# A change to a kernel

A Trainium2 kernel in Tile. Each change is traced through the code before it is run; then its result is given, and at the end why.

## The inputs

From the reference program:

~~~python
D_MODEL = 1024
BATCH = 1
SEQ = 1024
DEPTH = 1
DEC_BATCH = 8
DEC_SEQ = 8
PAST_LEN = 4096
PAGE_SIZE = 128
HEAD_DIM = 64
ATTN_W = D_MODEL // 2
CONV_W = D_MODEL // 4
POOL_W = D_MODEL - ATTN_W - CONV_W
MIX_W = ATTN_W + CONV_W + POOL_W
N_Q_HEADS = ATTN_W // HEAD_DIM
N_KV_HEADS = 2
Q_PER_KV = N_Q_HEADS // N_KV_HEADS
KV_W = N_KV_HEADS * HEAD_DIM
N_BRANCH = 3
CONV_HEADS = CONV_W // HEAD_DIM
CONV_K = 3
CONV_BUF = CONV_K - 1
POOL_WINDOWS = (2, 4, 8, 16)
POOL_GROUPS = len(POOL_WINDOWS)
POOL_GW = POOL_W // POOL_GROUPS
POOL_BUF = max(POOL_WINDOWS) - 1
CMP_BLOCK = 32
CMP_STRIDE = 16
SLC_BLOCK = 64
N_SLC = 16
WINDOW = 512
SLC_QBLOCK = 64
WIN_QBLOCK = 128
FFN_HIDDEN = -(-(8 * D_MODEL) // (3 * 256)) * 256
IN_WIDTHS = (ATTN_W,) + (KV_W,) * 6 + (N_Q_HEADS * N_BRANCH,) + (CONV_W,) * 3 + (POOL_W,)
IN_W = sum(IN_WIDTHS)
IN_SPLITS = tuple(np.cumsum(IN_WIDTHS)[:-1].tolist())
EPS = 1e-6
NEG = -1e30
FORCE = 1e4
ATTN_SCALE = HEAD_DIM ** -0.5
~~~

The reference program's inputs, by name, type and shape:

~~~text
x_prompt: float32 [1, 1024, 1024]
x_sample: float32 [8, 8, 1024]
cache_nsa_kv: float32 [1, 320, 128, 4, 2, 64]
state_win_kv: float32 [1, 8, 512, 2, 2, 64]
state_conv: float32 [1, 8, 2, 256]
state_pool: float32 [1, 8, 15, 256]
page_table: int32 [8, 32]
c_prompt: float32 [1, 1024]
c_sample: float32 [8, 1024]
norm_mix: float32 [1, 1024]
norm_ffn: float32 [1, 1024]
w_ada: float32 [1, 1024, 6144]
b_ada: float32 [1, 6144]
w_in: float32 [1, 1024, 2328]
w_out: float32 [1, 1024, 1024]
q_norm: float32 [1, 64]
k_norm: float32 [1, 3, 64]
cmp_pe: float32 [1, 2, 32, 64]
cmp_w1: float32 [1, 2, 2048, 64]
cmp_w2: float32 [1, 2, 64, 64]
conv_w: float32 [1, 3, 256]
conv_bias: float32 [1, 256]
pool_w: float32 [1, 4, 64, 64]
pool_scale: float32 [1, 256]
w_up: float32 [1, 1024, 5632]
w_down: float32 [1, 2816, 1024]
~~~

## The kernel

This version passes the check below. Parts that the changes do not touch are left out, as marked.

~~~python
from contextlib import ExitStack
import concourse.bass as bass
import concourse.tile as tile
from concourse import mybir
from concourse._compat import with_exitstack
F32 = mybir.dt.float32
F32R = mybir.dt.float32r
BF16 = mybir.dt.bfloat16
I32 = mybir.dt.int32
AF = mybir.ActivationFunctionType
OP = mybir.AluOpType
AX = mybir.AxisListType
PSUM = bass.MemoryType.PSUM
DRAM = bass.MemoryType.DRAM
P = 128
D = 1024
KT = D // P
SEQ = 1024
# ... lines 19 to 23 left out
HALF = 272
# ... lines 25 to 57 left out
class Kernel:
# ... lines 59 to 72 left out
    def run(self, *tasks):
        for prio, gen in tasks:
            self.spawn(prio, gen)
        while self.tasks:
            now = self.t["pe"]
            task = min((x for x in self.tasks if x[1] + MARGIN <= now), key=lambda x: x[0](), default=None)
            if task is None:
                task = min(self.tasks, key=lambda x: x[1])
                self.t["pe"] = max(now, task[1])
            try:
                task[1] = next(task[2]) or 0.0
            except StopIteration:
                self.tasks.remove(task)
# ... lines 86 to 93 left out
    def take(self, tag):
        f = self.free[tag]
        f.remove(min(f))
        return self.bank(tag)
# ... lines 98 to 129 left out
    def evac(self, out, in_, n, ready=None):
        r = self.t["pe"] if ready is None else ready
        if max(self.t["act"], r) + 0.06 + n * 0.00083 <= max(self.t["dve"], r) + 0.07 + n * 0.00104:
            self.nc.scalar.activation(out, in_, AF.Copy)
# ... lines 134 to 142 left out
    def split(self, hi, lo, src, n, ready=0.0, eng="dve"):
        self.last_hi = self.nc.scalar.activation(hi, src, AF.Copy)
        r = self.use("act", 0.09 + n * 0.00084, ready)
        return self.combine(lo, src, hi.bitcast(F32), OP.subtract, n, r, eng)
    def bank(self, tag="b"):
        return self.ps.tile([P, 512], F32, name="bank", tag=tag, bufs=self.tags[tag])
# ... lines 149 to 157 left out
    def constants(self):
# ... lines 159 to 167 left out
        nc.sync.dma_start(self.pt, i["ptab"])
        self.load = load
        ident = c.tile([P, P], F32, name="ident")
        nc.gpsimd.memset(ident, 0.0)
        nc.gpsimd.affine_select(out=ident, in_=ident, compare_op=OP.not_equal, fill=1.0, base=0,
                                pattern=[[-1, P]], channel_multiplier=1)
        self.ident = ident
        self.mean_d = c.tile([P, P], F32, name="mean_d")
        nc.vector.memset(self.mean_d, 1.0 / D)
        self.mean_h = c.tile([P, P], F32, name="mean_h")
        nc.vector.memset(self.mean_h, 0.0)
        nc.vector.memset(self.mean_h[0:64, 0:64], 1.0 / 64)
        nc.vector.memset(self.mean_h[64:128, 64:128], 1.0 / 64)
        self.eps = c.tile([P, 1], F32, name="eps")
        nc.vector.memset(self.eps, EPS)
        self.kgain = load("kgain", [P, 3])
        self.pe = load("peT", [P, 2, KT, 2])
        self.w2 = load("w2", [P, 64])
    def constants2(self):
        nc, c, load = self.nc, self.c, self.load
        self.bada = load("bada", [P, 6, KT])
        self.norm1 = load("norm1", [P, KT])
# ... lines 190 to 206 stand in the diff
            for k, wd in enumerate((2, 4, 8, 16)):
                h = slice(64 * (k % 2), 64 * (k % 2) + 64)
                nc.vector.tensor_scalar(pm[h, k // 2], pc[h], float(wd), None, op0=OP.min)
            nc.vector.reciprocal(self.pcnt, pm)
    def masks(self, c):
        nc = self.nc
        with self.pool("ctmp") as tp:
            z = tp.tile([P, P], F32, name="z")
            nc.gpsimd.memset(z, 0.0)
            def mask(out, n, pattern, base, cm, op):
                m = tp.tile([P, P], F32, name="m", bufs=3)
                nc.gpsimd.affine_select(out=m[:, :n], in_=z[:, :n], compare_op=op, fill=NEG, base=base,
                                        pattern=pattern, channel_multiplier=cm)
                nc.vector.tensor_copy(out, m[:, :n])
            self.m_slc = c.tile([P, SEQ], BF16, name="m_slc")
            nc.gpsimd.memset(self.m_slc, 0.0)
            mask(self.m_slc[:, SEQ - P:], P, [[-1, P]], 0, 1, OP.is_ge)
            self.m_edge = c.tile([P, 5 * P], BF16, name="m_edge")
            nc.gpsimd.memset(self.m_edge, 0.0)
            mask(self.m_edge[:, :P], P, [[1, P]], 0, -1, OP.is_gt)
            nc.vector.tensor_copy(self.m_edge[:, 4 * P:], self.m_slc[:, SEQ - P:])
            self.m_cmp = c.tile([P, 63], BF16, name="m_cmp")
# ... lines 229 to 234 left out
    def constants3(self, c):
        nc = self.nc
        tp = c
        ti = tp.tile([P, 1], I32, name="ti")
        nc.gpsimd.iota(ti, pattern=[[0, 1]], base=0, channel_multiplier=1)
        t7 = tp.tile([P, 1], I32, name="t7")
        nc.vector.tensor_scalar(t7, ti, 7, None, op0=OP.bitwise_and)
        tv = tp.tile([P, 1], F32, name="tv")
        nc.vector.tensor_copy(tv, t7)
        di = tp.tile([P, P], I32, name="di")
        nc.gpsimd.iota(di, pattern=[[1, P]], base=P, channel_multiplier=-1)
        d7 = tp.tile([P, P], I32, name="d7")
        nc.vector.tensor_scalar(d7, di, 7, None, op0=OP.bitwise_and)
        eq = tp.tile([P, P], F32, name="eq")
# ... lines 249 to 254 left out
        a = tp.tile([P, 4, 64], F32, name="a")
# ... lines 256 to 258 left out
        ge = tp.tile([P, 4, 64], F32, name="ge")
        nc.vector.tensor_scalar(ge, a, 0.0, None, op0=OP.is_ge)
        ok = tp.tile([P, 4, 64], F32, name="ok")
# ... lines 262 to 264 left out
        w = tp.tile([P, 8], F32, name="w")
# ... lines 266 to 270 left out
        si = tp.tile([P, 4, 2, 8, 8], F32, name="si")
# ... lines 272 to 276 left out
        hi = tp.tile([P, 8], F32, name="hi")
        for b2 in range(2):
            nc.gpsimd.iota(hi[64 * b2:64 * b2 + 64], pattern=[[-8, 8]], base=0, channel_multiplier=1,
                           allow_small_or_imprecise_dtypes=True)
        hg = tp.tile([P, 8], F32, name="hg")
        nc.vector.tensor_scalar(hg, hi, 0.0, None, op0=OP.is_ge)
        self.hind = c.tile([P, 8], F32, name="hind")
        nc.vector.scalar_tensor_tensor(self.hind, hi, 7.0, hg, op0=OP.is_le, op1=OP.mult)
    def square_sum(self, pool, ss, x, k, n, ready, width=384, eng="dve"):
        nc = self.nc
        sq = ss if k == 0 else pool.tile([P, width], F32, name="n_t", bufs=3)
        nc.scalar.activation(sq[:, :n], x, AF.Square)
        r = self.use("act", 0.09 + n * 0.00084, ready, table="silu")
        if k:
            r = self.combine(ss[:, :n], ss[:, :n], sq[:, :n], OP.add, n, r, eng)
        return r + 0.1
    def ordered(self, eng, f):
        with self.tc.issue_after(self.order[eng].ins) if eng in self.order else ExitStack():
            self.order[eng] = f()
        return self.order[eng]
    def front(self, h, np_, ap, tp):
        nc, i = self.nc, self.i
        self.order = {}
        A = lambda *a, **k: self.ordered("act", lambda: nc.scalar.activation(*a, **k))
        V = lambda name, *a, **k: self.ordered("dve", lambda: getattr(nc.vector, name)(*a, **k))
        M = lambda *a: self.ordered("pe", lambda: self.mm(*a))
        X = lambda dst, src: self.ordered("sp", lambda: nc.sync.dma_start(dst, src))
        ct = ap.tile([P, KT, 32], F32, name="ct")
        nc.scalar.dma_start(ct, i["cT"])
        self.sc = self.c.tile([P, KT, 32], F32, name="sc")
# ... lines 307 to 313 stand in the diff
        work = lambda: np_.tile([P, 384], F32, name="n_t", bufs=2)
        size = [384, 384, SEQ - CHUNKS[2][0]]
        def x_load(c):
            c0, n = CHUNKS[c]
            X(x[c], i["xT"][:, :, c0:c0 + n])
        def ada_load(y):
            wada[y] = []
            for g in range(4):
                t = ap.tile([P, 2, 256], F32, name="wada", bufs=12)
                X(t, i["wada"][(4 if y < 4 else 0) + g, :, y % 4 * 2:y % 4 * 2 + 2, :])
                wada[y].append(t)
        def token_load(y):
            raw.append(self.stream_tile().rearrange("p a b -> p (a b)")[:, 0:1120].rearrange("p (k m) -> p k m", k=4))
            X(raw[y], i["wtok"][:, y * 4:y * 4 + 4])
        def ada(y, acc):
            for k in range(2):
                for g in range(4):
                    M(acc[32 * g:32 * g + 32, 0:256], self.sc[:, y % 4 * 2 + k, :], wada[y][g][:, k, :],
                      y % 4 + k == 0, y % 4 + k == 4)
            del wada[y]
        def ada_rows(acc):
            t = ap.tile([P, 256], F32, name="ada_s")
            A(t, acc[:, 0:256], AF.Copy)
            return t
        def ada_turn(t, r):
            tr = self.bank()
            for j in range(2):
                self.ordered("pe", lambda: self.tr(tr[:, j * P:(j + 1) * P], t[:, j * P:(j + 1) * P]))
            for j in range(2):
                V("tensor_tensor", self.mod[:, r].rearrange("p (g j) b -> p j g b", j=2)[:, j],
                  tr[:, j * P:(j + 1) * P].rearrange("p (g m) -> p g m", m=32)[:, :, 0:9],
                  self.bada[:, r].rearrange("p (g j) -> p j g", j=2)[:, j][:, :, None].to_broadcast([P, 4, 9]), op=OP.add)
        def square(c, k):
            n = CHUNKS[c][1]
            t = ss if k == 0 else work()[:, :n]
            A(t[:, :n], x[c][:, k, :n], AF.Square)
            if k:
                V("tensor_tensor", ss[:, :n], ss[:, :n], t, op=OP.add)
        def hi(c, k):
            A(h[c][0][:, k, :size[c]], x[c][:, k, :size[c]], AF.Copy)
        def lo(c, k):
            V("tensor_tensor", h[c][1][:, k, :size[c]], x[c][:, k, :size[c]], h[c][0][:, k, :size[c]].bitcast(F32),
              op=OP.subtract)
        def starts(c):
            return 0, P, CHUNKS[c][1] - P
        def sums(c):
            m = self.bank()
            for q, a in enumerate(starts(c)):
                M(m[:, q:q + 1], ss[:, a:a + P], self.mean_d[:, 0:1], True, True)
            A(rt[c], m[:, 0:3], AF.Sqrt, bias=self.eps[:, 0:1])
            V("reciprocal", rt[c], rt[c])
            b = self.pair384(1)
            V("tensor_copy", b.rearrange("p (q m) -> p q m", q=3), rt[c][:, :, None].to_broadcast([P, 3, P]))
            return b
        def spread(c, b):
            n = CHUNKS[c][1]
            m = self.bank()
            for q, a in enumerate(starts(c)):
                z = slice(starts(c)[q - 1] + P - a if q else 0, P)
                M(m[:, a + z.start:a + P], b[z, q * P:q * P + P], self.ident[z, z], True, True)
            rs[c] = self.pair384(2 + c % 2)
            A(rs[c][:, :n], m[:, :n], AF.Copy)
        def scaled(c, k):
            n = size[c]
            V("scalar_tensor_tensor", x[c][:, k, :n], x[c][:, k, :n], s[:, k, 0:1], rs[c][:, :n], op0=OP.mult, op1=OP.mult)
        def hi2(c, k):
            A(h[c][0][:, k, :size[c]], x[c][:, k, :size[c]], AF.Identity, bias=sh[:, k, 0:1])
        def lo2(c, k):
            V("scalar_tensor_tensor", h[c][1][:, k, :size[c]], x[c][:, k, :size[c]], sh[:, k, 0:1],
              h[c][0][:, k, :size[c]].bitcast(F32), op0=OP.add, op1=OP.subtract)
        w = [tp.tile([P, KT, 280], F32R, name="wt_" + z) for z in ("hi", "lo")]
        def token(j, ks=range(KT), acc=None):
            acc = self.bank() if acc is None else acc
            c, a = j // 3, j % 3 * P
            for k in ks:
                for u, v in ((0, 0), (0, 1), (1, 0)):
                    M(acc[:, :280], h[c][u][:, k, a:a + P], w[v][:, k], k == u == v == 0, k == KT - 1 and u == 1)
            return acc
# ... lines 392 to 398 stand in the diff
        x_load(0)
        for y in range(3):
            ada_load(y)
        ss = self.pair384(0)
        for k in range(KT):
            square(0, k)
            hi(0, k)
            lo(0, k)
        acc = self.bank()
        ada(0, acc)
        ada_load(3)
        token_load(0)
        token_load(1)
        x_load(1)
        ada(1, acc)
        x_load(2)
        ada_load(4)
        ada(2, acc)
        b = sums(0)
        ada(3, acc)
        t = ada_rows(acc)
# ... lines 420 to 493 stand in the diff
        for d, a, n in ((self.vt, 0, 256), (self.gates, 256, 24)):
# ... lines 495 to 504 stand in the diff
        self.table = "sigmoid"
    def compress_setup(self, pool):
        nc = self.nc
        self.w1 = self.stream_tile()
        w1 = self.w1.rearrange("p a (b m) -> p (a b) m", m=P)
        self.w1 = w1
        with self.tc.issue_after(self.order["sp"].ins):
            nc.sync.dma_start(w1, self.i["w1"].rearrange("p v k m -> p (v k) m"))
            for x in range(2):
                self.compress_load(x)
        yield self.use("dma", 2.9, self.t["pe"]) + 2.5
        acc = yield from self.bank_of("b")
        with self.tc.issue_after(self.tok_last.ins):
            for kv in range(2):
                for k in range(KT):
                    self.mm(acc[:, 2 * kv:2 * kv + 2], w1[:, kv * KT + k, :], self.pe[:, kv, k, :], k == 0, k == KT - 1)
        pa = pool.tile([P, 4], F32, name="pe_a")
        nc.vector.tensor_copy(pa, acc[:, 0:4])
        self.give("b", self.use("dve", 0.1, self.t["pe"]))
        self.pec = self.c.tile([P, 1], F32, name="pec")
        pv = pool.tile([P, 1], F32, name="pe_v")
# ... lines 526 to 582 left out
    def compress_evac(self, uv, vt, pre, half, n=16):
# ... lines 584 to 586 left out
        for g in range(2):
            vg = vt.rearrange("p g (n c) -> p g n c", c=8)[:, g, dst]
            nc.scalar.activation(vg[0:64], src[64:128, 0, g], AF.Copy)
            nc.scalar.activation(vg[64:128], src[0:64, 1, g], AF.Copy)
# ... lines 591 to 599 left out
        raw = self.stream_tile()
# ... lines 601 to 619 left out
    def compress_post(self, pool, b, vt, pre, r, w=256):
# ... lines 621 to 642 left out
        nc.scalar.activation(ko, o[0][:, 0:w], AF.Copy)
# ... lines 644 to 671 left out
    def weights(self, pool, srcs, bufs=2, raw_bufs=2, lo_eng="dve"):
# ... lines 673 to 681 left out
        def split():
            i = st["s"]
            if i < len(srcs):
# ... lines 685 to 687 left out
                hi = pool.tile([P, D], F32R, name="w_hi", bufs=bufs)
                lo = pool.tile([P, D], F32R, name="w_lo", bufs=bufs)
                r = self.split(hi, lo, t, D, at, lo_eng)
                v = lambda a: a.rearrange("p (k m) -> p k m", m=P)
                st["hl"][i] = (v(hi), v(lo), r)
# ... lines 693 to 700 left out
    def project(self, w, h, ch, n, acc=None, ks=range(KT)):
        acc = self.bank() if acc is None else acc
# ... lines 703 to 706 left out
    def head_norm(self, pool, out, acc, n, gain, tag="b", done=None):
# ... lines 708 to 724 left out
    def conv_steps(self, pool, j):
# ... lines 726 to 732 left out
        r = lambda a, np_, n: a[:, np_:n].rearrange("p (b t) -> p b t", t=NT)
        def cg(ch, acc):
            c0, n = CHUNKS[ch]
            cgs[ch] = pool.tile([P, 384], F32, name="cgs", bufs=3)
            nc.scalar.activation(cgs[ch][:, :n], acc, AF.Copy)
            self.use("act", 0.09 + n * 0.00084, self.t["pe"])
        def ch_(ch, acc):
            c0, n = CHUNKS[ch]
            np_ = min(n, SEQ - c0)
            nc.vector.tensor_tensor(u[:, 2 + c0:2 + c0 + np_], acc[:, :np_], cgs[ch][:, :np_], op=OP.mult)
            y = ys[ch] = pool.tile([P, 384], F32, name="cy", bufs=3)
            parts = [(y[:, :np_], lambda k: u[:, c0 + k:c0 + k + np_])]
            if np_ < n:
                nc.vector.tensor_tensor(us[:, :, 2:], r(acc, np_, n), r(cgs[ch], np_, n), op=OP.mult)
                parts.append((r(y, np_, n), lambda k: us[:, :, k:k + NT]))
# ... lines 748 to 761 left out
    def pooling_steps(self, pool, j):
# ... lines 763 to 774 left out
        def step(ch, acc):
            c0, n = CHUNKS[ch]
            np_ = min(n, SEQ - c0)
            nc.scalar.activation(e[:, 15 + c0:15 + c0 + np_], acc[:, :np_], AF.Copy)
            if np_ < n:
                nc.scalar.activation(es[:, :, 15:], acc[:, np_:n].rearrange("p (b t) -> p b t", t=NT), AF.Copy)
# ... lines 781 to 783 left out
        def finish(r):
# ... lines 785 to 788 left out
            def double(dst, src, sh, rows):
                nc.vector.tensor_tensor(dst[rows, sh:], src[rows, sh:], src[rows, :E - sh], op=OP.add)
                nc.vector.tensor_copy(dst[rows, :sh], src[rows, :sh])
# ... lines 792 to 801 left out
            for g, sg in enumerate((s, s2)):
# ... lines 803 to 805 left out
                nc.vector.tensor_tensor(f[r_], sg[r_, 15:31], self.pcnt[r_, j], op=OP.mult)
                nc.vector.tensor_tensor(f[r_], f[r_], e[r_, 15:31], op=OP.subtract)
                nc.vector.scalar_tensor_tensor(e[r_, 15:], sg[r_, 15:], iw, e[r_, 15:], op0=OP.mult, op1=OP.subtract)
                nc.vector.tensor_copy(e[r_, 15:31], f[r_])
            yield self.use("dve", 4.0) + 0.3
            for c0, n in CHUNKS:
                m = self.bank()
                np_ = min(n, SEQ - c0)
                self.mm(m[:, :np_], pw, e[:, 15 + c0:15 + c0 + np_], True, True)
                if np_ < n:
                    self.mm(m[:, np_:n], pw, es[:, :, 15:], True, True)
                y = pool.tile([P, 384], F32, name="py")
                nc.scalar.activation(y[:, :n], m[:, :n], AF.Copy, scale=self.poolsc[:, j:j + 1])
                self.use("act", 0.22 + n * 0.001, self.t["pe"])
                nc.scalar.dma_start(self.mix_d[:, 6 + j, c0:c0 + n], y[:, :n])
            self.pooled += 1
        return step
    def input_projection(self, h):
        nc = self.nc
        zp_ = self.pool("zout", "left")
        zp = zp_.__enter__()
        self.vt = zp.tile([P, 9, 256], F32, name="vt_")
# ... lines 828 to 838 stand in the diff
        yield from self.hold(lambda: self.ahead)
        hn_, hn, pp_ = self.ahead
        zq_ = self.pool("zq", "left")
        self.q = zq_.__enter__().tile([P, 4, T], F32, name="q")
        self.zout = (zq_, zp_)
        order = ["kc", "vc", "cg0", "ch0", "bg0", "cg1", "ch1", "bg1", "p0", "ks", "p1", "kw", "q0", "q1", "q2", "q3"]
        self.ada2 = self.pool("ada2", "left")
        self.ada_pool = self.ada2.__enter__()
        with self.pool("z", "left") as z:
            load, split, get = self.weights(z, [self.i["win"][ORDER.index(n)] for n in order], raw_bufs=2, bufs=2)
            def tiles(names, step):
                for nm in names:
                    w = get()
                    load()
                    for ch, (c0, n) in enumerate(CHUNKS):
                        yield max(w[2], max(self.h_at[ch]))
                        if nm in PINNED:
                            heads = self.heads
                            acc = self.project(w, h, ch, n, None, range(KT // 2))
                            yield from self.hold(lambda: self.heads > heads)
                            with self.tc.issue_after(self.last_mean.ins):
                                self.project(w, h, ch, n, acc, range(KT // 2, KT))
# ... lines 861 to 866 left out
            def kcv(nm, ch, acc, c0, n):
                self.evac(self.kcv[:, nm == "vc", c0:c0 + n], acc, n)
            def qk(nm, ch, acc, c0, n):
                if nm[0] == "q":
                    out, gain, done = self.q[:, int(nm[1]), c0:c0 + n], self.qgain[:, 0:1], None
                else:
                    j = int(nm == "kw")
                    out, gain = self.ksw[:, j, c0:c0 + n], self.kgain[:, 1 + j:2 + j]
                    done = lambda: nc.gpsimd.dma_start(self.o["kskwT"][:, j, c0:c0 + n], out)
                self.spawn(0, self.head_norm(hn, out, acc, n, gain, done=done))
            load()
            load()
            split()
            self.spawn(0.5, self.late_ada())
            yield from tiles(["kc", "vc"], kcv)
            yield from self.hold(lambda: self.formed == 1)
            pp_.__exit__(None, None, None)
            nc.gpsimd.dma_start(self.o["kcvcT"], self.kcv)
            z0 = self.z_steps
            self.spawn(lambda: 0.9 if self.octets <= PACE * (self.z_steps - z0) else 1.5, self.compress_more())
            with self.pool("conv") as cv:
                for j in range(2):
# ... lines 889 to 894 stand in the diff
                    step = self.pooling_steps(pl, j)
                    yield from tiles(["p" + str(j)], lambda nm, ch, acc, c0, n: step(ch, acc))
                    yield from tiles(names, qk)
                    yield from self.hold(lambda: self.pooled > j)
            with self.pool("pre") as pp:
                self.spawn(0.6, self.more_ahead(pp))
                yield from tiles(["q0", "q1", "q2", "q3"], qk)
                yield from self.hold(lambda: self.formed == 3)
            yield from self.hold(lambda: self.prompt_at and self.heads == 18 and 5 in self.ada_at)
            hn_.__exit__(None, None, None)
        self.ada2.__exit__(None, None, None)
    def first_ahead(self):
        yield from self.hold(lambda: self.front_done)
        hn_, pp_ = self.pool("hn"), self.pool("pre")
        self.ahead = hn_, hn_.__enter__(), pp_
        yield from self.up_weights_ahead(pp_.__enter__(), 0)
    def more_ahead(self, pool):
        for j in range(1, AHEAD_W):
            yield from self.up_weights_ahead(pool, j)
    def up_weights_ahead(self, pool, j):
        nc = self.nc
        raw = pool.tile([P, 2, D], F32, name="p_raw")
# ... lines 917 to 935 left out
    def late_ada(self):
# ... lines 937 to 950 left out
        for i, (r, k) in enumerate(steps):
# ... lines 952 to 962 left out
            for h in range(2):
# ... lines 964 to 971 left out
                for j in range(2):
                    for x in range(2):
                        v = tr[:, j * P + 64 * x:j * P + 64 * x + 64].rearrange("p (q m) -> p q m", m=32)
                        nc.vector.tensor_tensor(mod[:, h, j, x], v[:, :, 0:9],
                                                bada[:, h, j, x][:, :, None].to_broadcast([P, 2, 9]), op=OP.add)
                self.give(tag, self.use("dve", 0.8, self.t["pe"]))
            if r == 4:
                nc.vector.scalar_tensor_tensor(self.s2, self.mod[:, 4], 1.0,
                                               self.norm2[:, :, None].to_broadcast([P, KT, 9]), op0=OP.add, op1=OP.mult)
# ... lines 981 to 990 left out
        self.acc = None
# ... lines 992 to 1002 left out
    def scores(self, pool, u, j, half, br):
# ... lines 1004 to 1009 left out
        if br == "slc":
            kj, off = 0, (0 if j < 7 else 64)
            seg = [(1, 64 - off, ns)] + ([(0, 0, nc_)] if j < 7 else [])
            lo, hi, mask, m0 = off, 64 + ns, self.m_slc, SEQ - ns - 64
        else:
            kj, off = 1, 64 + w0
            seg = [(2, 0, nw)] + ([(0, nw, nc_)] if j == 7 else [])
            lo, hi = 64 + w0, 64 + ns
            mask, m0 = (self.m_edge, -64 - w0) if j >= 4 else (self.m_slc, SEQ - ns - 64)
        cut = [lo, hi] if hi - lo <= 512 else [lo, lo + (hi - lo + 127) // 128 * 64, hi]
# ... lines 1020 to 1030 left out
        Pt = pool.tile([P, 4, SEQ], F32, name="P", bufs=2)
        ready = 0.0
        K = self.K[kj]
        for hl in range(2):
# ... lines 1035 to 1037 left out
            for x, (pieces, parts) in enumerate(banks):
# ... lines 1039 to 1045 left out
                for g in range(2):
                    t[g] = self.t["pe"] + 0.1
                    for (y, col, p0, n, mk) in parts:
                        z = x if y == 0 else 0
                        self.last_evac = nc.vector.tensor_tensor_reduce(out=Pt[:, 2 * g + hl, col:col + n], in0=S[g][:, p0:p0 + n], in1=mk,
                                                       scale=-1.0, scalar=3e38, op0=OP.add, op1=OP.min,
# ... lines 1052 to 1057 left out
            for y, (b, col, n) in enumerate(seg):
                sy = st[:, :, y]
                for g in range(2):
                    Ps = Pt[:, 2 * g + hl, col:col + n]
                    nc.scalar.activation(Ps, Ps, AF.Exp, scale=-1.0, bias=sy[:, g, 0:1], accum_out=sy[:, g, 1:2])
                    ta = self.use("act", 0.14 + n * 0.00042, t[g] + 0.1, table="exp")
                nc.vector.reciprocal(sy[:, :, 2:3], sy[:, :, 1:2])
                if b == 0 and j == 0:
                    nc.vector.tensor_tensor(sy[:, :, 2:3], sy[:, :, 2:3], self.rowok[:, :, None].to_broadcast([P, 2, 1]), op=OP.mult)
                gate = self.gates[:, j].rearrange("p (g c) -> p g c", g=2)[:, :, 3 * r + b:3 * r + b + 1]
# ... lines 1068 to 1078 left out
    def values(self, pool, u, j, half, br, Pt, seg, ready):
# ... lines 1080 to 1094 left out
        A = self.acc
        q = []
        last = tiles[-1][0]
        def pv():
            pt, _, some = q.pop(0)
            self.together([lambda x=x, n=n, v=v, col=col, g=g: self.mm(
                A[64 * g:64 * g + 64, 0:256], v[g], pt[:n, x, 2 * g:2 * g + 2],
# ... lines 1102 to 1133 left out
        if br == "win":
            o = pool.tile([P, 2, P], F32, name="mo", bufs=2)
            nc.scalar.activation(o, A[:, 0:256].rearrange("p (r q) -> p r q", r=2), AF.Copy)
# ... lines 1137 to 1153 left out
    def sample_select(self, pool, p, st):
        nc = self.nc
        part = pool.tile([P, 12, P], F32, name="part", bufs=2)
        nm = pool.tile([P, 12], F32, name="nm", bufs=2)
        den = pool.tile([P, 12], F32, name="den", bufs=2)
        st.update(part=part, nm=nm, den=den)
# ... lines 1160 to 1179 left out
        for j, x in enumerate((8, 10)):
            nc.vector.tensor_tensor_reduce(out=sn[:, j], in0=S2[:, 64 * j:64 * j + 64], in1=self.m_new[:, p],
                                           scale=-1.0, scalar=3e38, op0=OP.add, op1=OP.min, accum_out=nm[:, x:x + 1])
        for j, x in enumerate((8, 10)):
            nc.scalar.activation(sn[:, j], sn[:, j], AF.Exp, scale=-1.0, bias=nm[:, x:x + 1], accum_out=den[:, x:x + 1])
# ... lines 1185 to 1195 left out
        self.mm(g[:, 0:24], self.sel[:, p], self.gates[:, 8], True, True)
# ... lines 1197 to 1201 left out
        nc.vector.tensor_tensor(ga, g[:, 0:24].rearrange("p (h b) -> p b h", b=3),
                                self.hind[:, None, :].to_broadcast([P, 3, 8]), op=OP.mult)
# ... lines 1204 to 1223 left out
        nc.scalar.activation(ct[:, 0:2], tr[:, 0:256].rearrange("p (h c) -> p h c", h=2), AF.Copy)
        nc.scalar.activation(ct[64:128, 2:4], tr[0:64, 256:512].rearrange("p (h c) -> p h c", h=2), AF.Copy)
# ... lines 1226 to 1234 left out
        nc.scalar.activation(part[:, 11], o[:, 0:P], AF.Copy)
# ... lines 1236 to 1241 left out
        nc.vector.tensor_copy(part[:, 8:11:2], o[:, 0:256].rearrange("p (h c) -> p h c", h=2))
# ... lines 1243 to 1267 left out
    def sample_attention(self, pool):
# ... lines 1269 to 1276 left out
        for u in range(36):
# ... lines 1278 to 1292 left out
            if x < 8:
                i1 = st["bias"][:, 8 * x:8 * x + 8][:, :, None].to_broadcast([P, 8, 64])
                nc.vector.tensor_tensor_reduce(out=v(e), in0=v(S[:, 0:512]), in1=i1, scale=-1.0, scalar=3e38,
                                               op0=OP.add, op1=OP.min, accum_out=st["nm"][:, nx:nx + 1])
            else:
                nc.vector.tensor_tensor_reduce(out=e, in0=S[:, 0:512], in1=self.m_win, scale=-1.0, scalar=3e38,
# ... lines 1299 to 1301 left out
            nc.scalar.activation(e, e, AF.Exp, scale=-1.0, bias=st["nm"][:, nx:nx + 1],
# ... lines 1303 to 1306 left out
    def sample_values(self, pool, u, st, kv, e, nx, ready, src):
# ... lines 1308 to 1320 left out
        self.give("a", self.evac(st["part"][:, nx], o[:, 0:P], P))
# ... lines 1322 to 1327 left out
    def sample_combine(self, pool, st, p):
        nc = self.nc
        nm, den, part, gr = st["nm"], st["den"], st["part"], st["gr"]
# ... lines 1331 to 1336 left out
        for x, (a, b) in enumerate(br):
            nc.scalar.activation(w[:, a:b], nm[:, a:b], AF.Exp, scale=-1.0, bias=ds_[:, x:x + 1])
# ... lines 1339 to 1346 left out
        nc.vector.tensor_scalar(o, part[:, 11], gr[:, 0:1], None, op0=OP.mult)
        for c in range(11) if p < 3 else (8, 10, 0, 1, 2, 3, 4, 5, 6, 7, 9):
            nc.vector.scalar_tensor_tensor(o, part[:, c], w[:, c:c + 1], o, op0=OP.mult, op1=OP.add)
# ... lines 1350 to 1397 left out
    def residual(self, out, acc, m, c0, n, gate, x, pool):
        nc = self.nc
        np_ = min(n, SEQ - c0)
        nc.vector.scalar_tensor_tensor(out[:, :np_], acc[:, :np_], gate[:, m, 0:1], x[:, :np_], op0=OP.mult, op1=OP.add)
        if np_ < n:
            r = lambda a: a[:, np_:n].rearrange("p (b t) -> p b t", t=NT)
            tmp = pool.tile([P, NB, NT], F32, name="r_t", bufs=2)
            nc.vector.tensor_tensor(tmp, r(acc), gate[:, m, 1:9][:, :, None].to_broadcast([P, NB, NT]), op=OP.mult)
            nc.vector.tensor_tensor(r(out), r(x), tmp, op=OP.add)
        return self.use("dve", 0.13 + np_ * 0.00104 + (0.27 if np_ < n else 0), self.t["pe"] + 0.1)
# ... lines 1408 to 1417 left out
    def piece(self, pool, src, ready, eng="dve", names=("w_hi", "w_lo"), bufs=9):
        hi = pool.tile([P, 512], F32R, name=names[0], bufs=bufs)
        lo = pool.tile([P, 512], F32R, name=names[1], bufs=bufs)
        v = (lambda a: a) if len(src.shape) == 2 else self.halves
        r = self.split(v(hi), v(lo), src, 512, ready, eng)
        return hi, lo, r
# ... lines 1424 to 1427 left out
    def output_projection(self, wp, pool, nt, x1, opened):
# ... lines 1429 to 1434 left out
        raw, ws, mx, parts = [], [], self.mix0, {}
# ... lines 1436 to 1452 left out
        def mix(n=1):
            for _ in range(n):
                c, k0, t, at = mx.pop(0)
                with self.tc.issue_after(self.w_hi.ins) if c else ExitStack():
                    for k in range(2):
                        hi = pool.tile([P, HALF], F32R, name="mh", bufs=17)
                        lo = pool.tile([P, HALF], F32R, name="ml", bufs=17)
                        r = self.split(hi, lo, t[:, k], HALF, at)
                        parts[c, k0 + k] = (hi, lo, r)
# ... lines 1462 to 1478 left out
        for cs in groups:
            ss = {c: nt.tile([P, HALF], F32, name="n_ss", bufs=2) for c in cs}
            for m in range(KT):
                w = ws.pop(0)
                load()
                for c in cs:
                    yield max(w[0][2], parts[c, 0][2])
                    acc = self.bank()
# ... lines 1487 to 1494 left out
                    if c == 0 and m == 2:
                        with self.tc.issue_after(done.ins):
                            self.sample_store(3, self.bank(), self.co, self.smo)
# ... lines 1498 to 1509 left out
    def late_norm(self, nt, ch, x1, ss, ready):
        nc = self.nc
        c0, n = QUARTERS[ch]
        np_ = min(n, SEQ - c0)
# ... lines 1514 to 1516 left out
        self.mm(m[:, :n], self.mean_d, ss, True, True)
# ... lines 1518 to 1523 left out
        s, sh = self.s2, self.mod[:, 3]
        for x in range(KT):
# ... lines 1526 to 1529 left out
            if np_ < n:
                v = t[:, np_:n].rearrange("p (b t) -> p b t", t=NT)
                nc.vector.tensor_tensor(v, v, s[:, k, 1:9][:, :, None].to_broadcast([P, NB, NT]), op=OP.mult)
                nc.vector.tensor_tensor(v, v, sh[:, k, 1:9][:, :, None].to_broadcast([P, NB, NT]), op=OP.add)
                r = self.use("dve", 0.3)
            nc.scalar.activation(t[:, :np_], t[:, :np_], AF.Identity, scale=s[:, k, 0:1], bias=sh[:, k, 0:1])
# ... lines 1536 to 1539 left out
    def operands(self, pool, nt, p, i, x1, H):
        if p:
            hi, lo = [pool.tile([P, 7, HALF], F32R, name=f"b_{x}{i}") for x in ("hi", "lo")]
            hi, lo = [[a[:, y] for y in range(7)] for a in (hi, lo)]
        else:
            if i == 0:
                self.first = [[pool.tile([P, 4, HALF], F32R, name=f"b_{x}{y}") for x in ("hi", "lo")] for y in range(7)]
            hi, lo = [[self.first[y][x][:, i] for y in range(7)] for x in range(2)]
# ... lines 1548 to 1551 left out
        src = {4: (B21, B11, OP.subtract), 5: (B22,), 2: (B11,), 1: (B11, B22, OP.add), 3: (B12, B22, OP.subtract),
               7: (B21, B22, OP.add), 6: (B11, B12, OP.add)}
        H[p, i] = (hi, lo)
        for y, x in enumerate(PRODUCTS):
# ... lines 1556 to 1559 left out
            self.op_at[p] = self.split(hi[y], lo[y], t, HALF, r)
# ... lines 1561 to 1563 left out
    def up_operands(self, ra, rb):
        A11, A12 = ra[:, 0:512], ra[:, 512:1024]
        A21, A22 = rb[:, 0:512], rb[:, 512:1024]
        return {4: (A22,), 5: (A11, A12, OP.add), 2: (A21, A22, OP.add), 1: (A11, A22, OP.add), 3: (A11,),
                7: (A12, A22, OP.subtract), 6: (A21, A11, OP.subtract)}
# ... lines 1569 to 1589 left out
    def up(self, fp, j, p, W, H, step):
        nc = self.nc
        bank = {}
        g = self.pair(0 if (j, p) == (0, 1) else p + 2 * (j % 2 == 0))
        t1 = lambda name: fp.tile([P, HALF], F32, name=name, bufs=1)
        for y, x in enumerate(PRODUCTS):
            key = {4: "b", 5: "c", 2: "b", 1: "a", 3: "c", 7: "a", 6: "c"}[x]
            first = key not in bank
            yield max(W[y][2], self.op_at[p] if y == 0 else 0.0)
            if first:
                bank[key] = self.bank()
            acc = bank[key][:, :HALF]
# ... lines 1602 to 1605 left out
            b = bank["b"][:, :HALF]
            r = self.t["pe"]
            dve = lambda o, s, z, op: nc.vector.tensor_tensor(o, s, z, op=op)
            if x == 4:
                m4 = t1("f_m")
                nc.scalar.activation(m4, acc, AF.Copy)
                self.use("act", 0.32, r)
            elif x == 5:
                w5 = m4
                dve(w5, m4, acc, OP.subtract)
# ... lines 1616 to 1620 left out
            elif x == 3:
# ... lines 1622 to 1624 left out
                dve(v, v, b, OP.subtract)
# ... lines 1626 to 1641 left out
    def down_operands(self, pool, j, p, g, r):
# ... lines 1643 to 1648 left out
        def form(x, a, b):
            u, v = {5: ("A", 0), 6: ("A", 1), 7: ("C", 0), 4: ("C", 1)}[x]
# ... lines 1651 to 1653 left out
            self.combine(T[x], a, T[b] if isinstance(b, int) else b, OP.subtract, HALF, r, "pool")
# ... lines 1655 to 1667 left out
        self.forming += [lambda f=f, v=v: f(*v) for f, v in (
            (form, (5, B1[:, 1], B1[:, 0])), (form, (7, B2[:, 1], B1[:, 1])), (parts, (B1[:, 0:1], 0)),
            (form, (6, B2[:, 1], 5)), (form, (4, B2[:, 0], 6)), (parts, (B2, 1)), (parts, ("A", 3)), (parts, ("C", 5)))]
# ... lines 1671 to 1685 left out
        raw = {}
# ... lines 1687 to 1732 left out
    def down_plan(self):
# ... lines 1734 to 1736 left out
        raw, temp = {}, {}
# ... lines 1738 to 1748 left out
        def form(x, e):
# ... lines 1750 to 1757 left out
            for z in range(q):
# ... lines 1759 to 1761 left out
                else:
                    w = self.wts.tile([P, 512], F32, name="w_s", bufs=2)
                    at = self.combine(w, t[:, z], X[:, z], OP.subtract if x == 3 else OP.add, 512, r, "pool")
# ... lines 1765 to 1767 left out
                hi, lo = [pool.tile([P, 512], F32R, name=nm, bufs=bufs) for nm in names]
                if x == 7:
                    self.nc.scalar.activation(hi, w, AF.Copy, scale=-1.0)
                    at = self.use("act", 0.52, at)
                    self.nc.vector.scalar_tensor_tensor(lo, w, -1.0, hi.bitcast(F32), op0=OP.mult, op1=OP.subtract)
                    self.use("dve", 0.6, at)
                else:
                    self.split(hi, lo, w, 512, at)
                self.d_w[x, 2 * e + z] = hi, lo
# ... lines 1777 to 1779 left out
        def update(e):
            X = self.d_x[:, 2 * e:2 * e + groups[e][1]]
            t, r = raw["b", e]
            for z in range(groups[e][1]):
                self.combine(X[:, z], t[:, z], X[:, z], OP.subtract, 512, r, "pool")
# ... lines 1785 to 1830 left out
    def x1_back(self, c, h):
        n = min(HALF, SEQ - c * HALF)
        with self.tc.issue_after(self.g_load.ins):
            self.nc.sync.dma_start(self.x2[c][:, 4 * h:4 * h + 4, :n], self.x1_d[:, 4 * h:4 * h + 4, c * HALF:c * HALF + n])
# ... lines 1835 to 1837 left out
    def down_run(self, dp):
        nc = self.nc
        self.dp = dp
        x2 = self.x2 = {}
        self.d_x = dp.tile([P, 11, 512], F32, name="d_x")
        for c in range(4):
            x2[c] = dp.tile([P, KT, HALF], F32, name=f"x2{c}")
        xs = dp.tile([P, KT, NS], F32, name="x2s")
        n3 = SEQ - 3 * HALF
        bank = {}
        s = 0
        self.down_pump(s)
        def done(m, c):
            t = x2[c][:, m]
            if c == 3:
                v = t[:, n3:].rearrange("p (b t) -> p b t", t=NT)
                nc.vector.tensor_tensor(v, v, self.mod[:, 5, m, 1:9][:, :, None].to_broadcast([P, NB, NT]), op=OP.mult)
# ... lines 1855 to 1857 left out
        def out(x, p, i):
            m, c = {2: (i, 0), 1: (i, 0), 6: (i, 1), 7: (4 + i, 1), 4: (4 + i, 0), 5: (4 + i, 1), 3: (i, 1)}[x]
            c += 2 * p
            self.down_gate(x2[c][:, m], bank["xyyyyzz"[(2, 1, 6, 7, 4, 5, 3).index(x)], p][i][:, :HALF], m, c)
            if x in (1, 4, 5, 3):
                done(m, c)
        for f, (x, p) in enumerate(self.d_phases):
            key = "xyyyyzz"[(2, 1, 6, 7, 4, 5, 3).index(x)], p
            new = x in (2, 1, 5)
            if new:
                bank[key] = [self.bank() for _ in range(4)]
            last = f == len(self.d_phases) - 1
            def product(i, k):
                w, g = self.d_w[x, k], self.d_g[f, k]
                c = slice(P * i, P * i + P)
                self.mm3(bank[key][i][:, :HALF], (w[0][:, c], w[1][:, c]), g, new and k == 0, k == 10, not new)
# ... lines 1874 to 1880 left out
            for k in range(11):
# ... lines 1882 to 1885 left out
                if f == 1 and k == 5:
                    nc.gpsimd.memset(x2[3][:, :, n3:], 0.0)
# ... lines 1888 to 1964 left out
    def build(self):
# ... lines 1966 to 1975 left out
        self.raw = {}
# ... lines 1977 to 1981 left out
        self.constants()
        self.base = self.ctx.enter_context(self.pool("base", "left"))
        self.pairs = 0
        self.co = self.base.tile([P, P], F32, name="co3")
        self.smo = self.base.tile([P, 4, 2, NT], F32, name="smo3")
        st_ = self.pool("stream", "left")
        self.stream = st_.__enter__()
        cp_ = self.pool("cmp", "left")
        self.cp = cp = cp_.__enter__()
        kp_ = self.pool("kv")
        kp = kp_.__enter__()
        self.kv = kp.tile([P, 4, T], F32, name="kv_")
        self.ksw, self.kcv = self.kv[:, 0:2], self.kv[:, 2:4]
        self.kcp = kp.tile([P, 64], F32, name="kcp")
        hp_ = self.pool("h")
        hp = hp_.__enter__()
        h = [(hp.tile([P, KT, n], F32R, name=f"h_hi{c}"), hp.tile([P, KT, n], F32R, name=f"h_lo{c}"))
             for c, (_, n) in enumerate(CHUNKS)]
        self.mix_d = self.dram.tile([P, 8, T], F32, name="mix_d")
        self.w_d = self.dram.tile([AHEAD_W, P, 7, 2, 512], F32, name="w_d")
        self.formed = 0
        self.w1 = None
# ... lines 2004 to 2010 stand in the diff
        self.psum_phase("ps_s", {"S": 6, "a": 2})
        self.cmp_tags = ("S", "a")
        with self.pool("att", "left") as ap:
            self.K = [[ap.tile([P, 64 + SEQ], F32R, name=f"k{x}{j}") for x in "hl"] for j in range(2)]
            with ExitStack() as opened:
                self.run((0, self.attention(ap, kp_, opened)), (3, self.sample(opened, cp, range(EARLY, NB))))
        for p in self.zout:
            p.__exit__(None, None, None)
        cp_.__exit__(None, None, None)
        st_.__exit__(None, None, None)
        self.psum_phase("ps_f", {"b": 8})
        self.x1_d = self.dram.tile([P, KT, T], F32, name="x1_d")
        self.g_d = self.dram.tile([P, 2, 7, NH // 2, 2, HALF], F32, name="g_d")
        self.g_r = self.dram.tile([P, 2, 7, 2, HALF], F32, name="g_r")
        self.hidden = {}
        self.gs = None
        self.forming = []
        self.stores = []
        self.steps = 0
        self.run((1, self.tail()))
        self.ps_ctx.__exit__(None, None, None)
# ... lines 2032 to 2034 left out
def layout(inp):
# ... lines 2036 to 2049 left out
    d["qgain"] = c(np.tile(f["q_norm"][0], 2)[:, None])
# ... lines 2051 to 2055 left out
    gates = w[:, 1280:1304]
# ... lines 2057 to 2063 left out
    d["wtok"] = feat(np.concatenate([vs, vw, gates], 1))
# ... lines 2065 to 2086 left out
    raw = pool[:, :, 0:2].reshape(NPOOL, 8, 8, 2, 2, 2, 64)
    raw = raw.transpose(0, 3, 6, 4, 2, 5, 1).reshape(NPOOL, P, 256)
# ... lines 2089 to 2143 left out
~~~

## The check

Each version is built for the chip and then run in the instruction-level simulator with its race detector on. The run must end, and the outputs must be finite and agree with the reference within bounds. A version can fail by a data race, a semaphore race, a deadlock, NaN or inf, wrong values, a read of memory that it has not written, or a refusal by the build. The simulator fills memory that was never written with NaN and refuses most reads of bytes that still belong to an earlier tile. Tile gives a tile its slot at its first write; tiles of one tag take their slots in the order in which the code first writes them, while other ready work may be reordered; a deadlock over slots is found when the kernel is built.

## Change 1, to the kernel above

~~~diff
--- before.py
+++ after.py
@@ -190,17 +190,17 @@
         self.norm2 = load("norm2", [P, KT])
         qg = load("qgain", [P, 1])
         self.qgain = c.tile([P, 1], F32, name="qgain_s")
-        nc.vector.tensor_scalar(self.qgain, qg, 0.125, None, op0=OP.mult)
+        self.qgain_raw = qg
         self.convw = load("convw", [P, 2, 3])
         self.convb = load("convb", [P, 2])
         self.poolsc = load("poolsc", [P, 2])
         self.mod = c.tile([P, 6, KT, 9], F32, name="mod")
+        self.pcnt = c.tile([P, 2, 16], F32, name="pcnt")
         self.s1 = c.tile([P, KT, 9], F32, name="s1")
         self.s2 = c.tile([P, KT, 9], F32, name="s2")
     def pool_counts(self):
         nc, c = self.nc, self.c
         with self.pool("ctmp") as tp:
-            self.pcnt = c.tile([P, 2, 16], F32, name="pcnt")
             pc = tp.tile([P, 16], F32, name="pc")
             nc.gpsimd.iota(pc, pattern=[[1, 16]], base=1, channel_multiplier=0, allow_small_or_imprecise_dtypes=True)
             pm = tp.tile([P, 2, 16], F32, name="pm")
@@ -307,7 +307,7 @@
         A(self.sc, ct, AF.Silu)
         x = [np_.tile([P, KT, 384], F32, name="x0"),
              self.kv.rearrange("p v t -> p (v t)")[:, 0:KT * 384].rearrange("p (k t) -> p k t", k=KT),
-             np_.tile([P, KT, 320], F32, name="x2")]
+             tp.tile([P, KT, 320], F32, name="x2")]
         rt = [np_.tile([P, 3], F32, name=f"n_rt{c}") for c in range(3)]
         s, sh = self.s1, self.mod[:, 0]
         wada, raw, rs = {}, [], {}
@@ -392,7 +392,7 @@
         def out(j, acc):
             r = rt[j // 3][:, j % 3:j % 3 + 1]
             A(self.vt[:, j, 0:256], acc[:, 0:256], AF.Copy, scale=r)
-            V("tensor_scalar", self.gates[:, j, :], acc[:, 256:280], r, None, op0=OP.mult)
+            A(self.gates[:, j, :], acc[:, 256:280], AF.Copy, scale=r)
         def run(f, c, ks):
             for k in ks:
                 f(c, k)
@@ -420,74 +420,79 @@
         ada_turn(t, 1)
         V("scalar_tensor_tensor", s, self.mod[:, 1], 1.0, self.norm1[:, :, None].to_broadcast([P, KT, 9]),
           op0=OP.add, op1=OP.mult)
-        spread(0, b)
         ada_load(5)
         ada_load(6)
         for k in range(KT):
             A(w[0][:, k], raw[k // 4][:, k % 4], AF.Copy, scale=s[:, k, 0:1])
             V("scalar_tensor_tensor", w[1][:, k], raw[k // 4][:, k % 4], s[:, k, 0:1], w[0][:, k].bitcast(F32),
               op0=OP.mult, op1=OP.subtract)
-        out(0, token(0))
-        run(hi, 1, range(5))
+        spread(0, b)
+        t0 = token(0)
+        run(hi, 1, range(4))
         run(lo, 1, range(4))
+        out(0, t0)
+        run(hi, 1, range(4, 8))
+        run(lo, 1, range(4, 8))
+        run(scaled, 0, range(8))
         out(1, token(1))
-        run(hi, 1, range(5, 8))
-        run(lo, 1, range(4, 8))
         ss = self.pair384(0)
-        run(square, 1, range(2))
-        out(2, token(2))
-        run(square, 1, range(2, 8))
-        b = sums(1)
+        run(square, 1, range(4))
+        t2 = token(2)
+        out(2, t2)
+        run(square, 1, range(4, 8))
         acc = self.bank()
         ada(4, acc)
         ada_load(7)
         t3 = token(3)
-        run(scaled, 0, range(8))
+        b = sums(1)
+        run(hi, 2, range(4))
+        run(lo, 2, range(4))
+        ada(5, acc)
         spread(1, b)
         out(3, t3)
-        run(hi, 2, range(8))
-        run(lo, 2, range(8))
-        ada(5, acc)
+        run(hi, 2, range(4, 8))
         ada(6, acc)
         out(4, token(4))
         ss = self.pair384(0)
-        run(square, 2, range(8))
+        run(square, 2, range(4))
         ada(7, acc)
         t = ada_rows(acc)
         t5 = token(5, range(4))
         ada_turn(t, 0)
+        run(square, 2, range(4, 8))
         token(5, range(4, 8), t5)
         self.tok_last = self.order["pe"]
         out(5, t5)
         b = sums(2)
         run(hi2, 0, range(8))
-        run(lo2, 0, range(8))
+        run(lo2, 0, range(4))
         spread(2, b)
         t6 = token(6)
         v = x[2][:, :, SEQ - CHUNKS[2][0]:]
         r3 = lambda a: a.rearrange("p k (b t) -> p k b t", t=NT)
         bc = lambda a: a[:, :, 1:9][:, :, :, None].to_broadcast([P, KT, NB, NT])
+        sb = work()[:, 0:32 * KT].rearrange("p (k m) -> p k m", m=32)
+        V("tensor_copy", sb, sh[:, :, 0:1].to_broadcast([P, KT, 32]))
         V("tensor_tensor", v, v, rs[2][:, None, 256:320].to_broadcast([P, KT, NS]), op=OP.mult)
         V("tensor_tensor", r3(v), r3(v), bc(s), op=OP.mult)
         V("tensor_tensor", r3(v), r3(v), bc(sh), op=OP.add)
-        sb = work()[:, 0:32 * KT].rearrange("p (k m) -> p k m", m=32)
-        V("tensor_copy", sb, sh[:, :, 0:1].to_broadcast([P, KT, 32]))
+        run(lo2, 0, range(4, 8))
         out(6, t6)
+        m = self.bank()
+        for y in range(2):
+            for g in range(4):
+                M(m[32 * g:32 * g + 32, 0:280], sb[:, 4 * y + g], raw[y][:, g], y == 0, y == 1)
+        t7 = token(7)
+        part = work()[:, 0:280]
+        A(part, m[:, 0:280], AF.Copy)
         acc = self.bank()
         for k in range(KT):
             M(acc[64:128, 0:280], v[:, k], raw[k // 4][:, k % 4], k == 0, k == KT - 1)
         m = self.bank()
-        for y in range(2):
-            for g in range(4):
-                M(m[32 * g:32 * g + 32, 0:280], sb[:, 4 * y + g], raw[y][:, g], y == 0, y == 1)
-        V("memset", self.gates[0:64, 8], 0.0)
-        V("tensor_copy", self.gates[64:128, 8], acc[64:128, 256:280])
+        M(m[:, 0:280], self.mean_d, part, True, True)
+        out(7, t7)
+        A(self.gates[64:128, 8], acc[64:128, 256:280], AF.Copy)
         A(self.vt[64:128, 8, 0:256], acc[64:128, 0:256], AF.Copy)
-        part = work()[:, 0:280]
-        A(part, m[:, 0:280], AF.Copy)
-        out(7, token(7))
-        m = self.bank()
-        M(m[:, 0:280], self.mean_d, part, True, True)
         run(scaled, 1, range(8))
         run(hi2, 1, range(8))
         run(lo2, 1, range(8))
@@ -495,10 +500,10 @@
             V("scalar_tensor_tensor", d[:, 0:8], m[:, None, a:a + n].to_broadcast([P, 8, n]), float(D // 32), d[:, 0:8],
               op0=OP.mult, op1=OP.add)
         run(scaled, 2, range(8))
+        A(h[2][0][:, :, 256:320], v, AF.Copy)
+        V("tensor_tensor", h[2][1][:, :, 256:320], v, h[2][0][:, :, 256:320].bitcast(F32), op=OP.subtract)
         run(hi2, 2, range(8))
         run(lo2, 2, range(8))
-        A(h[2][0][:, :, 256:320], v, AF.Copy)
-        V("tensor_tensor", h[2][1][:, :, 256:320], v, h[2][0][:, :, 256:320].bitcast(F32), op=OP.subtract)
         nc.gpsimd.dma_start(self.o["vtok"][0:8].rearrange("j p f -> p j f"), self.vt[:, 0:8])
         nc.gpsimd.dma_start(self.o["vtok"][8, 64:128], self.vt[64:128, 8])
         A(self.gates, self.gates, AF.Sigmoid)
@@ -828,11 +833,13 @@
         self.gates = zp.tile([P, 9, 24], F32, name="gates")
         self.vcp = zp.tile([64, P], F32, name="vcp")
         self.spawn(0.6, self.first_ahead())
+        nc.gpsimd.memset(self.gates[0:64, 8], 0.0)
         with self.pool("tok", "left") as tp:
             with self.pool("norm") as np_:
                 with self.pool("ada") as ap:
                     self.front(h, np_, ap, tp)
         self.front_done = True
+        nc.vector.tensor_scalar(self.qgain, self.qgain_raw, 0.125, None, op0=OP.mult)
         self.t.update(pe=56.0, act=58.0, dve=64.0, pool=50.0, dma=45.0)
         self.h_at = [[50.0] * KT, [60.0] * KT, [66.0] * KT]
         yield 0.0
@@ -889,6 +896,7 @@
                     st = dict(zip(("cg", "ch", "bg"), self.conv_steps(cv, j)))
                     yield from tiles([n + str(j) for n in ("cg", "ch", "bg")],
                                      lambda nm, ch, acc, c0, n: st[nm[:2]](ch, acc))
+            self.pool_counts()
             with self.pool("pooling") as pl:
                 self.pooled = 0
                 for j, names in ((0, ["ks"]), (1, ["kw"])):
@@ -2004,7 +2012,6 @@
         self.post_free = True
         self.selected = 0
         self.constants2()
-        self.pool_counts()
         early = lambda: 0.9 if self.octets * 30 < EARLY * 4 * self.z_steps else 2
         self.run((1, self.input_projection(h)), (early, self.compress(cp, range(EARLY), 1)))
         hp_.__exit__(None, None, None)
~~~

### Trace

1. The hunks, in order.
- `constants2`: the `qgain` scaling on VectorE is replaced by `self.qgain_raw = qg`. `pcnt` [P,2,16] is created here instead of in `pool_counts`.
- `front` setup: `x2` [P,8,320] F32 moves from `np_` to `tp`.
- `out`: the gates copy goes from VectorE to ScalarE, PSUM columns 256:280 to SBUF.
- `front` body: `spread(0)`, the `hi`/`lo` splits of chunks 1 and 2, the squares, `sums(1)`, `ada(5)`, `lo2(0)`, `sb`, `part`, token 7 and the gates row 8 are reordered. The memset of `gates[0:64, 8]` leaves.
- End of `front`: the writes of `h[2][..][:, :, 256:320]` move ahead of `hi2`/`lo2` of chunk 2.
- `input_projection`: a GpSimd memset of `gates[0:64, 8]` before `front`, and the `qgain` scaling after it.
- Before `pooling`: `self.pool_counts()`. In `build` that call goes.

2. `qgain`. `qg = load("qgain", [P, 1])` is kept under `self.qgain_raw`. The only write of `self.qgain` is now after `self.front_done = True`. The printed reader is `qk`, through `self.qgain[:, 0:1]` for names starting with "q". Those run in `tiles(["q0", ...])`, after that line. Operands are [P,1] in SBUF with an immediate, legal on VectorE. Closed by the position of the new `tensor_scalar`.

3. `pcnt`. Is it read before it is written? `finish` reads `self.pcnt[r_, j]`, and `pooling_steps` is called only inside `with self.pool("pooling")`, after `self.pool_counts()`. `nc.vector.reciprocal(self.pcnt, pm)` writes it all, and `pm` gets its four pieces first: k=0 and 1 write rows 0:64 and 64:128 of column block 0, and k=2 and 3 those of block 1. The `ctmp` pool opens after `conv` has closed. It adds 16·4 + 32·4 = 192 bytes, which is small. Closed.

4. `x2` in `tp`. It takes 8·320·4 = 10240 bytes a partition. `tok` encloses `norm` and `ada`, so the tile outlives all uses in `front`, and those bytes leave `np_`. The total while all three pools are open is unchanged. Closed by the nesting of the three `with` lines.

5. Gates. `A(self.gates[:, j, :], acc[:, 256:280], AF.Copy, scale=r)` reads PSUM and a [P,1] scale. The Trainium skill (ScalarE: Activation LUTs) says that scale may be a per-partition pointer. Row 8 has partitions 0:64 from the GpSimd memset in SBUF and 64:128 from `A(self.gates[64:128, 8], acc[64:128, 256:280], AF.Copy)`. Both stand before `A(self.gates, self.gates, AF.Sigmoid)`. Closed.

6. `wada` slots, 12 with 4 a load. Before the loop over `w`, loads 0 to 3 have been consumed by `ada(0)` to `ada(3)`. Loads 4, 5 and 6 hold 12 tiles. `ada_load(7)` comes after `ada(4)`, whose matmuls are the last readers of load 4. No load waits for a reader placed later in the code. Closed.

7. `ss`, `b`, `rs`. `sums(0)` reads the first `ss`, then `square(1, 0..7)` fills the second, all eight before `b = sums(1)`. The third `ss` is created after `sums(1)`. The `b` of chunk 0 is read by `spread(0, b)` before `sums(1)` makes another. `rs[0]` is pair 2: its readers, `run(scaled, 0, range(8))`, precede `spread(2, b)`, which takes pair 2 again. `rs[1]` on pair 3 is read by `scaled(1)` later and no other spread takes it. `rt[1]` is made before `out(3, t3)`, and `rt[2]` before `out(6, t6)`. The body of `pair384` is left out; the order holds by these lines.

8. Does `scaled(0)`, now ahead of token 1, disturb a token? `token` reads `h[c][u]`, not `x`. `hi(0, k)` and `lo(0, k)` were done for all k before. `hi2(0)` overwrites `h[0]` after token 2. Closed.

9. Coverage of `h` before each token. `token` runs `for k in ks: for u, v in ((0, 0), (0, 1), (1, 0))` and reads `h[c][u][:, k, a:a + P]`, so it needs both halves for k = 0..7.
- Chunk 0 (tokens 0 to 2): hi and lo 0..7 from the first loop.
- Chunk 1 (tokens 3 to 5): `run(hi, 1, range(4))`, `run(lo, 1, range(4))`, `run(hi, 1, range(4, 8))`, `run(lo, 1, range(4, 8))`. Complete before `t3`.
- Chunk 2 (tokens 6 and 7): the old `run(hi, 2, range(8))` and `run(lo, 2, range(8))` are removed. The new lines are `run(hi, 2, range(4))`, `run(lo, 2, range(4))` and, after `out(3, t3)`, `run(hi, 2, range(4, 8))`. Is there a `run(lo, 2, range(4, 8))`?

10. Following the code from there to `t6 = token(6)`: `ada(6, acc)`, `out(4, token(4))`, `run(square, 2, range(4))`, `ada(7, acc)`, `ada_rows`, `t5`, `ada_turn(t, 0)`, `run(square, 2, range(4, 8))`, the rest of token 5, `out(5, t5)`, `sums(2)`, `run(hi2, 0, range(8))`, `run(lo2, 0, range(4))`, `spread(2, b)`. The squares write `ss` and work tiles, and `lo2(0)` writes `h[0][1]`. None writes `h[2][1][:, 4:8]`. The hunk runs unbroken over this stretch, so no omitted line can hold the write. Other writers of `h[2][1]` are the columns 256:320 and `run(lo2, 2, range(8))`, both after tokens 6 and 7.

11. Trips of token 6, with c = 2 and a = 0. At k = 0, u = 1 it reads `h_lo2[:, 0, 0:128]`, written by `lo(2, 0)`. At k = 3 it is written likewise. At k = 4, u = 1 it reads `h_lo2[:, 4, 0:128]`, with no earlier write. The last trip, k = 7, is the same. Token 7 reads columns 128:256 of k = 4..7, also unwritten. Could old contents serve? `h_lo2` is a fresh tile of `hp`, and its bytes have no earlier write under this tile. Never-written bytes hold NaN in the simulator, and bytes of an earlier tile are refused to these matmuls. No schedule supplies them, since a dependency can only be drawn to an earlier write, and the later `lo2` is ordered after the read.

12. Remaining places. `sb` is the next work tile and `part` the one after it; with two slots, `sb` is read by matmuls traced before `part` is written. The first `m` is copied to `part` before the name is reused, and the final adds use the `mean_d` bank. Its scale is 32 equal rows · 1/1024 · 32 = 1. The four `sb` groups write separate quadrants, 32g to 32g+31. The Trainium skill (PSUM — Partial Sum Buffer) says that groups in different quadrants of one bank are independent. The `v` columns 256:320 are disjoint from `size[2]` = 256, so moving their split earlier is harmless.

13. Weighing. The only fault found is the missing low split of chunk 2 for k = 4..7. It is certain on every schedule and is met at token 6. NaN in `vt` and `gates` would follow from it, but the unwritten read comes first. The forecast is a failure by a read of memory never written, with NaN as the next most likely label.

Verdict before the run: it reads memory that it has not written, or goes out of bounds (chance of passing: 3 in 100).

### Result

The version read memory that it had not written, or went out of bounds.

~~~text
RuntimeError: Attempt to read data for sbuf tensor h_lo2_108 (id: 23) accessed memory that's uninitialized
~~~

## Trying a fix

Steps 9 to 11 of the trace found this fault. The message names `h_lo2_108`, the low tile of chunk 2, whose k = 4..7 have no write before `t6 = token(6)`. A repair has to supply `run(lo, 2, range(4, 8))` after the high half and before that token.

~~~diff
--- before.py
+++ after.py
@@ -452,4 +452,5 @@
         out(3, t3)
         run(hi, 2, range(4, 8))
+        run(lo, 2, range(4, 8))
         ada(6, acc)
         out(4, token(4))
~~~

`lo` for k = 4..7 reads `x[2]` and the high half just written, both before `scaled(2)` changes `x[2]`, so tokens 6 and 7 find all eight low slices. The patch adds no tile and no bank. Four VectorE instructions join the ordered chain after `out(3, t3)`, and none waits on later code. The remaining risk is a second fault behind the first: the moved `x2`, the memset of `gates`, or the pool and bank order in left-out lines. Chance of passing: 85 in 100.

The patched version passed the check.

The pass confirms that the low half of chunk 2 for k = 4..7 was all that the check found missing; the patched version was not run on a chip. The patch cures the fault: it supplies the residuals and keeps the rest of the reordering. It gives up no part of the change. No printed line shows another place to mend. The moved `x2` and the early memset passed with the rest and are not proven alone.

## Why change 1 failed

The rule that decides is the stated check: memory never written may not be read as a plain matmul's operand, as it is here. Tile makes a read wait only for writes that stand earlier in the code, so it could not supply the missing one. Before the change, `run(lo, 2, range(8))` stood ahead of `token(6)` and wrote the slices that it reads.

By the code a chip would be harmed too: leftover SBUF contents would be multiplied by `w[0]` and added into the results for tokens 6 and 7 (not run).

The trace in hindsight. The forecast was right. Steps 9, 10 and 11 decided it, and they hold. Step 7 leaned on the unprinted body of `pair384`, and step 12's "`size[2]` = 256" on the unprinted `CHUNKS`, though the 256:320 slices and the width of 320 support it. The pass of the patched version leaves steps 2 to 8 and 12 uncontradicted in the simulator. It settles nothing about a chip. The NaN that step 13 mentions was not seen in a run.

To carry over. When a change splits a full-range producer call into part-range calls spread among other work, add up the ranges for each tile written, such as the paired `hi` and `lo` halves here, and check that every range a consumer reads is written before that consumer.
